# A change to a kernel

A Trainium2 kernel in raw Bass. Each change is traced through the code before it is run; then its result is given, and at the end why.

## The inputs

From the reference program:

~~~python
D_MODEL = 1024
BATCH = 1
SEQ = 1024
DEPTH = 1
DEC_BATCH = 8
DEC_SEQ = 4
PAST_LEN = 8192
PAGE_SIZE = 128
DN_HEADS = 8
DN_HEAD_DIM = 64
DN_WIDTH = DN_HEADS * DN_HEAD_DIM
QKV_DIM = 3 * DN_WIDTH
CONV_W = 4
DN_CHUNK = 64
S5_GROUP_CH = 16
S5_WIDTH = D_MODEL // 2
S5_GROUPS = S5_WIDTH // S5_GROUP_CH
S5_STATE = 64
IN_COLS = QKV_DIM + DN_WIDTH + 2 * DN_HEADS + S5_WIDTH + 2 * D_MODEL
MOE_GROUPS = 4
EXPERTS_PER_GROUP = 8
N_EXPERTS = MOE_GROUPS * EXPERTS_PER_GROUP
TOP_K = 2
EXPERT_FF = 256
RMS_EPS = 1e-6
L2_EPS = 1e-6
kernel_name = 'hybrid_gdn_s5_hmoe_step'
~~~

The reference program's inputs, by name, type and shape:

~~~text
x_prompt: float32 [1, 1024, 1024]
x_sample: float32 [8, 4, 1024]
state_conv: float32 [1, 8, 3, 1536]
state_delta: float32 [1, 8, 8, 64, 64]
state_ssm_re: float32 [1, 8, 32, 64]
state_ssm_im: float32 [1, 8, 32, 64]
norm_mix_w: float32 [1, 1024]
w_in: float32 [1, 1024, 4624]
conv_w: float32 [1, 4, 1536]
a_log: float32 [1, 8]
dt_bias: float32 [1, 8]
head_norm_w: float32 [1, 64]
w_a_up: float32 [1, 512, 1024]
s5_lambda_re: float32 [1, 32, 64]
s5_lambda_im: float32 [1, 32, 64]
s5_log_step: float32 [1, 32]
s5_b_re: float32 [1, 32, 64, 16]
s5_b_im: float32 [1, 32, 64, 16]
s5_c_re: float32 [1, 32, 16, 64]
s5_c_im: float32 [1, 32, 16, 64]
s5_d: float32 [1, 512]
w_glu: float32 [1, 512, 512]
w_b_up: float32 [1, 512, 1024]
w_o: float32 [1, 1024, 1024]
norm_ffn_w: float32 [1, 1024]
w_router_coarse: float32 [1, 1024, 4]
w_router_fine: float32 [1, 1024, 32]
w_expert_up: float32 [1, 32, 1024, 512]
w_expert_down: float32 [1, 32, 256, 1024]
norm_final_w: float32 [1024]
~~~

## The kernel

This version passes the check below. Parts that the changes do not touch are left out, as marked.

~~~python
from contextlib import ExitStack
import concourse.bass as bass
from concourse import mybir
F32 = mybir.dt.float32
I32 = mybir.dt.int32
ALU = mybir.AluOpType
ACT = mybir.ActivationFunctionType
AX = mybir.AxisListType.X
D = 1024
SEQ = 1024
NB, TS = 8, 4
NS = NB * TS
NT = SEQ + NS
KD = D // 128
TT_ = (NT + 127) // 128
# ... lines 16 to 29 left out
NG, EG = 4, 8
E = NG * EG
FF = 256
EPS = 1e-6
RT, STRIP = 96, 32
NSTRIP = RT // STRIP
NSLOT = 128 // STRIP
# ... lines 37 to 42 stand in the diff
TSTRIP = NT // 4
KB0 = TBK // L
ARENA = 50020
# ... lines 46 to 55 left out
def hybrid_step(nc, x_p, x_s, st_conv, st_delta, st_re, st_im, norm_mix, w_in, conv_w, a_log, dt_bias, head_norm,
# ... lines 57 to 60 left out
    with ctx:
        def sb(name, shape, dt=F32):
            return ctx.enter_context(nc.sbuf_tensor(name, shape, dt))
        def dram(name, shape, dt=F32):
            return nc.dram_tensor(name, shape, dt, kind="Internal").ap()
        def sem(name):
            return ctx.enter_context(nc.semaphore(name))
        u_d = dram("u_d", (G, GC, L, KS))
        yg_d = dram("yg_d", (G, GC, L, KS))
        y2_d = dram("y2_d", (SW // 128, 128, NT))
        z_d = dram("z_d", (HP, 128, NT))
        gate_d = dram("gate_d", (2, KD, 128, NT))
        kk_d = dram("kk_d", (HP, 2, NC_, C, C))
        t_d = dram("t_d", (HP, 2, NC_, C, C))
        na_d = dram("na_d", (HP, 2, NC_, HC, HC))
        gc_d = dram("gc_d", (H, SEQ))
        beta_d = dram("beta_d", (H, SEQ))
        gs_d = dram("gs_d", (2, TS, NB, H))
        qs_d = dram("qs_d", (3, TS, NB, DN))
# ... lines 80 to 86 stand in the diff
        head_ones = sb("head_ones", [128, 128])
        head_sel = sb("head_sel", [H, HP, 128])
        later = sb("later", [128, 128])
# ... lines 90 to 95 left out
        def at(off, *dims):
            n = 1
            for d in dims:
                n *= d
            v = arena[:, off:off + n]
            if len(dims) == 2:
                return v.rearrange("p (a b) -> p a b", a=dims[0])
            if len(dims) == 3:
                return v.rearrange("p (a b c) -> p a b c", a=dims[0], b=dims[1])
            return v
# ... lines 106 to 219 left out
        xg = [at(q2 + i * D, D) for i in range(2)]
# ... lines 221 to 226 left out
        yo = [at(o, D) for o in (q2 + 6144 + 4 * RT, q + 9216 + 2336, q + 9216 + 2336 + D)]
# ... lines 228 to 232 left out
        yg = [at(i * D, D) for i in range(2 * TT_)]
# ... lines 234 to 248 left out
        def small(*dims):
            n = 1
            for d in dims:
                n *= d
            off[0] += n
            return at(off[0] - n, *dims)
        lg, lf = small(TT_, NG), small(TT_, NG, EG)
        m4, p4, ohg, sc4 = small(TT_), small(TT_), small(TT_, NG), small(TT_, NG)
        fs, fm, oh8, sc8 = small(TT_, EG), small(TT_, EG), [small(TT_, EG) for _ in range(2)], small(TT_, EG)
        m8, w12, e2 = [small(TT_) for _ in range(2)], [small(TT_) for _ in range(2)], small(TT_)
        E12 = [small(TT_, NG, EG) for _ in range(2)]
        Mt, Pfx, slot, sc32 = small(TT_, E), small(TT_, E), small(TT_, E), small(TT_, E)
        tot, tiles, incl, before, cnt, e_slot = [small(E) for _ in range(6)]
        zero = sb("zero", [128, 128])
        te_i = sb("te_i", [1, NTILE + 1], I32)
        NOV, OWN = NTILE - E, 3
        assert NOV % OWN == 0 and NOV // OWN <= TT_
        SKIP = 8192.0
        pos, y_pos = small(2, TT_), small(TT_)
# ... lines 268 to 274 stand in the diff
        N1 = sb("N1", [128, 4, HP, NC_])
        gcP = sb("gcP", [128, 2, C])
# ... lines 277 to 281 left out
        P = ctx.enter_context(nc.psum_tensor("P", [128, 8, 512], F32))
# ... lines 283 to 288 left out
        s_job = sem("s_job")
        s_jev = sem("s_jev")
        s_6 = sem("s_6")
# ... lines 292 to 367 left out
        s_xr = [sem("s_xr0"), sem("s_xr1")]
        s_x = [sem(f"s_xt{i}") for i in range(3)] + s_z + s_gt + s_xr
# ... lines 370 to 374 left out
        s_h2d = [sem("s_h2d0"), sem("s_h2d1")]
        s_h2s = [s_ygd, s_U]
        H2S = [16 * L * 4, 16 * L]
        s_io = sem("s_io")
# ... lines 379 to 382 left out
        s_zid = sem("s_zid")
        s_sct = sem("s_sct")
        s_idn = sem("s_idn")
        s_idx = sem("s_idx")
        s_te = sem("s_te")
        s_yz = sem("s_yz")
# ... lines 389 to 394 left out
        s_yoa = sem("s_yoa")
        s_yov = sem("s_yov")
        s_yod = [sem(f"s_yod{i}") for i in range(3)]
        s_yg = [sem(f"s_yg{i}") for i in range(3)]
        s_acc = sem("s_acc")
        s_sqf = sem("s_sqf")
        s_yout = sem("s_yout")
        s_yst = [sem("s_yst0"), sem("s_yst1")]
        s_wf = sem("s_wf")
# ... lines 404 to 411 stand in the diff
        s_qsd = [sem("s_qsd0"), sem("s_qsd1")]
        s_inv = sem("s_inv")
# ... lines 414 to 427 left out
        JOBS = [("u", j) for j in range(4)] + [("z", j) for j in range(4)] + [("g", j) for j in range(8)]
        N_JOBS_S5 = len(JOBS)
        J_W, J_Y = 5, 12
        AB = len(JOBS)
# ... lines 432 to 435 left out
        N_JOBS = len(JOBS)
# ... lines 437 to 448 left out
        def rows(i):
            return min(128, NT - 128 * i)
        WORD = [TT_ - 1, TT_ - 2] + list(range(TT_ - 2))
        ORDER = [TT_ - 1] + list(range(TT_ - 1))
        def summed_by_pe(p):
            return p % 2 == 1
# ... lines 455 to 461 left out
        n7_scan = N7_X + N7_Y + 1 + 12 + sum({"q": 1 + 1, "k": 1 + 1 + 2 + 1, "v": 1 + 1 + 1}[k] for k, _ in
                                       JOBS[AB + 1:N_JOBS_QKV]) + 2 * HP
        def N7_R(i):
            return n7_scan + NC_ + 2 * HP + 1 + i + 1
        def expert_tiles(eng, run):
            run(0, E)
            eng.wait_ge(s_te, 1)
            count = eng.value_load(te_i[0:1, NTILE:NTILE + 1], min_val=0, max_val=NTILE)
            for lo in range(E, NTILE, TGROUP):
                with eng.If(count > lo):
                    run(lo, lo + TGROUP)
        def slot_of(i, s):
            return (NSTRIP * i + s) // NSLOT, (NSTRIP * i + s) % NSLOT
        def strip_of(slot):
            return slice(STRIP * slot, STRIP * slot + STRIP)
        def new_chunks(i, lo):
            return range(slot_of(i, 0)[0] if i == lo else slot_of(i - 1, NSTRIP - 1)[0] + 1, slot_of(i, NSTRIP - 1)[0] + 1)
        def chunk_last_tile(c):
            return (NSLOT * c + NSLOT - 1) // NSTRIP
        def whole_rows(i):
# ... lines 482 to 491 stand in the diff
        @block.gpsimd
        def _(pool):
# ... lines 494 to 507 left out
            link(pool.affine_select(out=later[:], in_=later[:], compare_op=ALU.is_ge, fill=0.0, base=-1,
# ... lines 509 to 511 left out
            pool.sem_inc(s_yz, 1)
            for b in range(2):
                link(pool.memset(stage[b].rearrange("p (s k) -> p s k", s=L)[:, 0:L - TS, K5:KS], 0.0))
            pl = Count(pool, s_pool)
# ... lines 516 to 518 left out
            pool.sem_inc(s_HB, 1)
# ... lines 520 to 522 left out
            for hp in range(HP):
# ... lines 524 to 529 left out
                pl(pool.tensor_tensor(KQ[:, hp], KQ[:, hp], DTt, ALU.mult))
# ... lines 531 to 534 left out
            for b in range(2):
                pl(pool.memset(NAz[b], 0.0))
            pool.sem_inc(s_nzz, 1)
            pool.wait_ge(s_jev, N_JOBS)
# ... lines 539 to 542 left out
                    pool.tensor_tensor(ring[c % 2], src[:, :, c, :], N1[:, q, :, c].unsqueeze(2).broadcast_to([128, HP, C]),
                                       ALU.mult).then_inc(s_kb, 1)
                    pool.wait_ge(s_kb, 3 * c + 1 + (KB, VB, KDr).index(ring))
# ... lines 546 to 554 stand in the diff
                pool.wait_ge(s_pos, p + 1)
                if p == TT_ - 1:
                    pool.wait_ge(s_xg[0], 16)
                for j in range(2):
                    pool.indirect_dma_start(x_d, bass.IndirectOffsetOnAxis(pos_i[0:n, j, i:i + 1], 0), h2[p % 2][0:n, :],
                                            None, bounds_check=E * RT - 1, oob_is_err=False).then_inc(s_h2d[p % 2], 16)
                if p == TT_ - 2:
# ... lines 562 to 604 stand in the diff
            def bank6():
                if n6[0]:
                    pe.wait_ge(s_6f, n6[0])
                n6[0] += 1
                return P[:, 6, :]
# ... lines 610 to 614 left out
            def job(n, between=None):
# ... lines 616 to 622 left out
                for k in range(KD):
# ... lines 624 to 631 left out
                    if l:
                        m.then_inc(s_job, 1)
# ... lines 634 to 637 left out
            pe.transpose(bank6()[:, 0:65], PARN[0:65, :], ident[0:65, 0:65]).then_inc(s_6, 1)
            def first_job(j, k0):
# ... lines 640 to 644 left out
                if (j, k0) == (NBK - 1, 4):
                    m.then_inc(s_job, 1)
            for i in range(TT_):
# ... lines 648 to 654 left out
                m.then_inc(s_6, 1)
# ... lines 656 to 664 left out
            def discretized():
# ... lines 666 to 670 left out
                m.then_inc(s_6, 1)
# ... lines 672 to 713 left out
            m.then_inc(s_6, 1)
# ... lines 715 to 779 left out
            def samples(m):
                pe.wait_ge(s_vs, m - AB)
                pe.transpose(bank7()[0:NS, 0:128], VS[:, "qkv".index(JOBS[m][0])].rearrange("p t n -> p (t n)"),
                             ident).then_inc(s_7, 1)
# ... lines 784 to 803 left out
            for n in range(AB, N_JOBS_QKV + 2):
                def between(k):
# ... lines 806 to 822 left out
                    if post1(m) and k == (6 if JOBS[m - 1][0] == "v" and JOBS[m][0] == "q" else
                                          5 if JOBS[m][0] == "k" or m == AB + 1 else 7):
                        pe.wait_ge(s_conv, m - AB)
                        pe.transpose(bank7()[0:3 + 3 * NB, 0:128], CV[:, m % 2, :], ident).then_inc(s_7, 1)
# ... lines 827 to 838 left out
            i.then_inc(s_6, 1)
            for n in range(N_JOBS_QKV + 2, N_JOBS):
                hp = n - N_JOBS_QKV - 2
                def decay_rows(k):
                    if hp < HP and k in (0, 2):
                        q = k // 2
                        pe.matmul(bank6()[:, :], head_sel[:, hp, :], gc_row[0:H, 512 * q:512 * q + 512], start=True,
                                  stop=True).then_inc(s_6, 1)
                job(n, decay_rows)
            def blocks(q):
                hp, c0 = q // 2, 8 * (q % 2)
                pe.wait_ge(s_tb[hp], 32)
                if q == 0:
                    pe.wait_ge(s_jev, N_JOBS)
# ... lines 853 to 859 left out
            def first(q):
                hp, c0 = q // 2, 8 * (q % 2)
# ... lines 862 to 870 left out
            for q in range(2 * HP):
# ... lines 872 to 882 left out
                i.then_inc(s_6, 1)
# ... lines 884 to 902 left out
            for c in range(NC_):
# ... lines 904 to 928 left out
                i.then_inc(s_6, 1)
# ... lines 930 to 945 left out
            i.then_inc(s_6, 1)
# ... lines 947 to 977 left out
            def router(i):
# ... lines 979 to 983 left out
                m.then_inc(s_6, 1)
            def places(i):
# ... lines 986 to 992 left out
                m.then_inc(s_6, 1)
            for b, o0, count in turned_groups:
# ... lines 995 to 1002 left out
                m.then_inc(s_7 if b == 5 else s_6, 1)
            def rows_back(p, o):
                i = WORD[p]
                t = 128 * i - PAIR
                return pe.transpose(P[0:rows(i), 2 * p + o // 4, 128 * (o % 4):128 * (o % 4) + 128],
                                    turned[o][:, t:t + rows(i)], ident)
# ... lines 1009 to 1096 left out
            def down(i):
                pe.wait_ge(s_hat, i + 1)
                pe.wait_ge(s_wd[i % NWE], 16 * (i // NWE + 1))
                if i >= 2:
                    pe.wait_ge(s_yoa, i - 1)
                    pe.wait_ge(s_yov, i - 1)
                b = 2 + 2 * (i % 2)
                rows_of = [hactT[i % 2][:, :, strip_of(s)] for s in range(NSTRIP)]
                for o, n, last in ((0, 512, (0, 1)), (1, FF, (2,))):
                    for k in range(2):
                        for s in range(NSTRIP):
                            m = pe.matmul(P[strip_of(slot_of(i, s)[1]), b + o, 0:n], rows_of[s][:, k, :],
                                          WD[i % NWE][:, k, 512 * o:512 * o + n], start=k == 0, stop=k == 1,
                                          skip_group_check=True)
                        for j, s in enumerate(last):
                            m = pe.matmul(P[strip_of(slot_of(i, NSTRIP)[1]), b + o, FF * j:FF * j + FF], rows_of[s][:, k, :],
                                          WD[i % NWE][:, k, D - FF:D], start=k == 0 and j == 0, stop=k == 1,
                                          skip_group_check=True)
# ... lines 1115 to 1121 stand in the diff
                else:
                    for c in new_chunks(lo, lo):
                        gathered(c)
                for i in range(lo, hi):
                    pe.wait_ge(s_w[i % NWE], up_count(i))
                    pe.wait_ge(s_xgT6, slot_of(i, NSTRIP - 1)[0] + 1)
                    if i >= 2:
                        pe.wait_ge(s_ha, i - 1)
                    for k in range(KD):
                        if k == 4:
                            pe.wait_ge(s_xgT7, slot_of(i, NSTRIP - 1)[0] + 1)
                        rows_of = [xgT[slot_of(i, s)[0] % 3][:, k, strip_of(slot_of(i, s)[1])] for s in range(NSTRIP)]
                        for s in range(NSTRIP):
                            m = pe.matmul(P[strip_of(s), i % 2, 0:384], rows_of[s], WU[i % NWE][:, k, 128:512],
                                          start=k == 0, stop=k == KD - 1, skip_group_check=True)
                        for s in range(NSTRIP):
                            m = pe.matmul(P[RT:128, i % 2, 128 * s:128 * s + 128], rows_of[s], WU[i % NWE][:, k, 0:128],
                                          start=k == 0 and s == 0, stop=k == KD - 1, skip_group_check=True)
                    m.then_inc(s_up, 1)
                    if i + 1 < hi:
                        for c in new_chunks(i + 1, lo):
                            gathered(c)
                    if i > lo:
                        down(i - 1)
                    pe.wait_ge(s_ha, i + 1)
                    bank = bank6()
                    for k in range(2):
# ... lines 1149 to 1154 stand in the diff
            expert_tiles(pe, run)
            pe.wait_ge(s_mix, 2)
            for p, i in enumerate(ORDER):
                if not summed_by_pe(p):
# ... lines 1159 to 1165 stand in the diff
                                      start=False, stop=j == 1)
                m.then_inc(s_job, 1)
        @block.vector
        def _(dve):
            link = Count(dve, s_dve)
            n6 = [0]
            def bank6(b=6):
                n6[0] += 1
                dve.wait_ge(s_6, n6[0])
                return P[:, b, :]
            def read6(ins):
                ins.then_inc(s_6f, 1)
                dve.wait_ge(s_6f, n6[0])
            for d in range(2):
                link(dve.memset(CTp[d], 0.0))
            dve.sem_inc(s_ctz, 1)
            read6(dve.tensor_copy(par[:], bank6()[:, 0:65]))
            def h_tile(i):
# ... lines 1184 to 1186 left out
                dve.wait_ge(s_6, 2 + i)
# ... lines 1188 to 1222 left out
            dve.sem_inc(s_disc, 1)
# ... lines 1224 to 1238 left out
            bk = bank6()
# ... lines 1240 to 1249 left out
            small = (sq[:, 2, :], sq[:, 3, :])
# ... lines 1251 to 1262 left out
            dve.sem_inc(s_Wp, 1)
# ... lines 1264 to 1324 left out
            dve.sem_inc(s_HB, 1)
# ... lines 1326 to 1342 left out
            dve.sem_inc(s_HB, 1)
            dve.sem_inc(s_fin, 2)
            def y_evict(a):
                if a % 2 == 0:
                    bk = bank6()
                else:
                    dve.wait_ge(s_7, N7_X + a // 2 + 1)
                    bk = P[:, 7, :]
                for b in range(2):
                    g = 2 * a + b
                    ins = dve.scalar_tensor_tensor(Y5[:, g, :], U[:, g, :], Dt[:, g:g + 1], bk[:, b * KS:(b + 1) * KS],
# ... lines 1354 to 1417 left out
            for n in QSTEPS:
# ... lines 1419 to 1421 left out
                if post1(m):
# ... lines 1423 to 1427 left out
                    dve.wait_ge(s_raw, m - AB)
                    sa = acc[:, SEQ:NT].rearrange("p (n t) -> p n t", n=NB)
                    for i in range(1, 4):
# ... lines 1431 to 1433 left out
                        ins = dve.scalar_tensor_tensor(sa, sr[:, :, i:i + TS], wcol, sa, ALU.mult, ALU.add)
# ... lines 1435 to 1437 left out
                    dve.wait_ge(s_conv, m - AB)
# ... lines 1439 to 1442 left out
                if n == AB + 8:
# ... lines 1444 to 1451 left out
                    dve.sem_inc(s_px, 1)
# ... lines 1453 to 1468 left out
            bk = bank6().rearrange("p (q a b c) -> p q a b c", q=4, a=HP, b=2)
# ... lines 1470 to 1493 left out
            dve.sem_inc(s_inv, 1)
# ... lines 1495 to 1517 left out
            for q in range(2 * HP):
                c0 = 8 * (q % 2)
# ... lines 1520 to 1532 left out
            for c in range(NC_):
# ... lines 1534 to 1536 left out
                bk = bank6()
                dve.tensor_tensor(S2[(c + 1) % 2].rearrange("p a b -> p (a b)"), Sd.rearrange("p a b -> p (a b)"),
                                  bk[:, 0:HP * DH], ALU.add).then_inc(s_S, 1)
                dve.wait_ge(s_S, c + 2)
                dve.sem_inc(s_6f, 1)
# ... lines 1542 to 1544 left out
                if n == 6 * TS - 1:
                    dve.sem_inc(s_so, 1)
# ... lines 1547 to 1551 left out
            dve.sem_inc(s_os, 1)
# ... lines 1553 to 1569 left out
            dve.sem_inc(s_mix, 1)
            link(dve.memset(lg, 0.0))
            link(dve.memset(lf, 0.0))
            def h2_tile(p):
                n = rows(WORD[p])
                read6(dve.tensor_copy(h2T[p % 2][:, 0:4, 0:n], bank6().rearrange("p (k t) -> p k t", k=4)[:, :, 0:n]))
            def router(p):
                i = WORD[p]
                n = rows(i)
                bk = bank6()
# ... lines 1580 to 1586 stand in the diff
            link(dve.memset(Pfx[:, 0, :], 0.0))
            link(dve.tensor_tensor_scan(columns, ones[:], ones[:], -1.0, ALU.mult, ALU.add))
            def first_largest(o, v, top, scratch, highest, n):
                link(dve.scalar_tensor_tensor(scratch, v, top, desf[:, 0:n], ALU.is_equal, ALU.mult))
                link(dve.tensor_reduce(highest, scratch, AX, ALU.max))
                link(dve.tensor_scalar(o, scratch, highest, None, ALU.is_equal))
            def choose(p):
                i = WORD[p]
                c = slice(i, i + 1)
                group, chosen = ohg[:, i, :], sc32[:, 0, :].rearrange("p (g e) -> p g e", g=NG)
                link(dve.tensor_reduce(m4[:, c], lg[:, i, :], AX, ALU.max))
                first_largest(group, lg[:, i, :], m4[:, c], sc4[:, i, :], e2[:, c], NG)
                link(dve.tensor_tensor(chosen, lf[:, i], group.unsqueeze(2).broadcast_to([128, NG, EG]), ALU.mult))
                link(dve.tensor_reduce(fs[:, i, :], chosen.rearrange("p g e -> p e g"), AX, ALU.add))
                link(dve.tensor_reduce(m8[0][:, c], fs[:, i, :], AX, ALU.max))
                first_largest(oh8[0][:, i, :], fs[:, i, :], m8[0][:, c], sc8[:, i, :], e2[:, c], EG)
# ... lines 1603 to 1615 left out
            def places(p):
                i = WORD[p]
                bk = bank6()
                link(dve.tensor_scalar(sc32[:, 0, :], bk[:, 0:E], float(RT), SKIP, ALU.is_ge, ALU.mult))
                ins = dve.tensor_tensor(slot[:, i, :], bk[:, 0:E], e_slot, ALU.add)
# ... lines 1621 to 1633 left out
                dve.tensor_copy(pos_i[:, :, i], pos[:, :, i]).then_inc(s_pos, 1)
                dve.wait_ge(s_pos, p + 1)
            g = lambda t: t.rearrange("p t g e -> p t (g e)")
            def added(p):
# ... lines 1638 to 1641 left out
                dve.wait_ge(s_xr[p % 2], 16 + 16 * (p // 2 + 1))
                dve.tensor_tensor(x1[0:n, i, :].rearrange("p (a b) -> p a b", a=2), P[0:n, b:b + 2, :],
                                  xr[p % 2][0:n, :].rearrange("p (a b) -> p a b", a=2), ALU.add).then_inc(s_x1, 1)
            def normalised(p):
# ... lines 1646 to 1652 left out
                if p >= 2:
                    dve.wait_ge(s_h2d[p % 2], 32 * (p // 2))
# ... lines 1655 to 1726 left out
            def result_rows(j):
# ... lines 1728 to 1736 left out
                link(dve.tensor_copy(ypos_i[:, j, :], y_pos))
            def gathered(c):
                bk = bank6() if c > 0 else bank6(first_banks[0])
                if c >= 3:
                    dve.wait_ge(s_up, chunk_last_tile(c - 3) + 1)
                dve.tensor_copy(xgT[c % 3][:, 0:4].rearrange("p a b -> p (a b)"), bk).then_inc(s_xgT6, 1)
                dve.wait_ge(s_xgT6, c + 1)
                dve.sem_inc(s_6f, 1)
            def down(i):
                dve.wait_ge(s_dn, i + 1)
                last = strip_of(slot_of(i, NSTRIP)[1])
                for s in range(NSTRIP):
                    c, slot_ = slot_of(i, s)
                    if c >= 3:
                        dve.wait_ge(s_yod[c % 3], 16 * (c // 3))
                    m = dve.tensor_copy(yo[c % 3][strip_of(slot_), D - FF:D],
                                        P[last, 2 + 2 * (i % 2) + s // 2, FF * (s % 2):FF * (s % 2) + FF])
# ... lines 1754 to 1760 stand in the diff
                for i in range(lo, hi):
                    if i + 1 < hi:
                        for c in new_chunks(i + 1, lo):
                            gathered(c)
                    dve.wait_ge(s_ga, i + 1)
                    dve.tensor_tensor(hact[i % 2][0:RT].rearrange("n (k p) -> n p k", k=2), gact[i % 2][0:RT].rearrange("n (p k) -> n p k", k=2),
                                      P[0:RT, i % 2, 128:384].rearrange("n (p k) -> n p k", k=2), ALU.mult).then_inc(s_ha, 1)
# ... lines 1768 to 1776 left out
                    if i == 4:
                        dve.sem_inc(s_te, 1)
                    if i == 6:
                        for p in range(1, TT_, 2):
                            for j in range(2):
                                m = dve.tensor_scalar(DG[:, 2 * (p // 2) + j, :], ident, w12[j][:, ORDER[p]:ORDER[p] + 1], None,
                                                      ALU.mult)
                        m.then_inc(s_mix, 1)
                    if i > lo:
                        down(i - 1)
                    bk = bank6()
# ... lines 1788 to 1800 stand in the diff
                                         ALU.add).then_inc(s_acc, 1)
            def normed(p):
                i = ORDER[p]
                n = rows(i)
# ... lines 1805 to 1809 left out
                o = bank_sum(p).rearrange("p a b -> p (a b)") if summed_by_pe(p) else x1[0:n, i, :]
# ... lines 1811 to 1818 left out
        def _(act):
# ... lines 1820 to 1845 left out
            def evacuate(n, func):
                act.wait_ge(s_job, n + 1)
                o = stage_free()
                b = NBK * (n % 2)
                act.activation(blocks3(o[:, 0:NT]), P[:, b:b + NBK, 0:TBK], func).then_inc(s_jev, 1)
# ... lines 1851 to 1876 left out
            def u_job(n):
                act.wait_ge(s_job, n + 1)
# ... lines 1879 to 1890 left out
            bk = bank7()
# ... lines 1892 to 1896 left out
            bk = bank7().rearrange("p (q a c) -> p q a c", q=4, a=8)
# ... lines 1898 to 1908 left out
            act.sem_inc(s_CT, 1)
# ... lines 1910 to 1913 left out
            act.sem_inc(s_ud, 64)
# ... lines 1915 to 1945 left out
            bk = bank7()
            link(act.activation(FINO[:, 0:2, :].rearrange("p a b -> p (a b)"), bk[:, 0:256], ACT.Copy))
            read7(act.activation(FINO[0:GA, 2:4, :].rearrange("p a b -> p (a b)"), bk[0:GA, 256:512], ACT.Copy))
            act.sem_inc(s_fin, 2)
# ... lines 1950 to 1952 left out
            for j in range(4):
# ... lines 1954 to 1958 left out
                act.sem_inc(s_glu, 1)
# ... lines 1960 to 1966 left out
            act.sem_inc(s_free, 3)
            act.wait_ge(s_abp, 32)
            act.wait_ge(s_job, AB + 1)
# ... lines 1970 to 1978 left out
            act.wait_ge(s_jev, AB + 1)
            act.sem_inc(s_ab2, 1)
# ... lines 1981 to 2018 left out
            for n in QSTEPS:
                m = n - 1
                if post1(m):
# ... lines 2022 to 2026 left out
                    act.wait_ge(s_job, m + 1)
# ... lines 2028 to 2038 left out
                    act.wait_ge(s_raw, m - AB)
                m = n - 2
                if post1(m):
                    kind, hp = JOBS[m]
                    if kind == "v":
                        src, func = ACC[m % 2], ACT.Silu
                        act.wait_ge(s_conv, m - AB)
# ... lines 2046 to 2051 left out
                    act.activation(VS[:, "qkv".index(kind)].rearrange("p t n -> p n t"),
                                   src[:, SEQ:NT].rearrange("p (n t) -> p n t", n=NB), func).then_inc(s_vs, 1)
                    act.wait_ge(s_vs, m - AB)
# ... lines 2055 to 2062 left out
                if n == AB + 7:
# ... lines 2064 to 2068 left out
                    act.sem_inc(s_pair, 2)
                if post1(n - 1) and JOBS[n - 1][0] != "v" and not (post1(n - 2) and JOBS[n - 2][0] == "v"):
                    act.preload_act_table_set("silu_and_others")
                if post1(m):
                    bk = bank7()
# ... lines 2074 to 2077 left out
                if post1(m) and JOBS[m][0] != "v":
                    act.wait_ge(s_conv, m - AB)
# ... lines 2080 to 2093 left out
                if post1(m):
                    bk = bank7()
# ... lines 2096 to 2119 left out
            def w_chunk(c):
                act.activation(wT[c % 2].rearrange("p a b -> p (a b)"), bank7()[:, 0:HP * C], ACT.Copy, scale=-1.0).then_inc(s_wT, 1)
                act.wait_ge(s_wT, c + 1)
                act.sem_inc(s_7f, 1)
# ... lines 2124 to 2196 left out
            def gathered(c):
                bk = bank7() if c > 0 else bank7(first_banks[1])
                if c >= 3:
                    act.wait_ge(s_up, chunk_last_tile(c - 3) + 1)
                act.activation(xgT[c % 3][:, 4:8].rearrange("p a b -> p (a b)"), bk, ACT.Copy).then_inc(s_xgT7, 1)
                act.wait_ge(s_xgT7, c + 1)
                act.sem_inc(s_7f, 1)
            def down(i):
                act.wait_ge(s_dn, i + 1)
                wide = P[:, 2 + 2 * (i % 2):4 + 2 * (i % 2), :].rearrange("p a b -> p (a b)")
                for h, c in whole_rows(i):
                    if c >= 3:
# ... lines 2209 to 2218 stand in the diff
                for i in range(lo, hi):
                    act.wait_ge(s_up, i + 1)
                    if i >= 2:
                        act.wait_ge(s_ha, i - 1)
                    for s in range(NSTRIP):
                        h = slice(STRIP * s, STRIP * s + STRIP)
                        act.activation(gact[i % 2][h, 0:128], P[RT:128, i % 2, 128 * s:128 * s + 128], ACT.Silu)
                    act.activation(gact[i % 2][0:RT, 128:FF], P[0:RT, i % 2, 0:128], ACT.Silu).then_inc(s_ga, 1)
                    if i + 1 < hi:
                        for c in new_chunks(i + 1, lo):
                            gathered(c)
# ... lines 2230 to 2236 stand in the diff
                n = rows(i)
                a = 4 * (p % 2)
                if summed_by_pe(p):
                    act.wait_ge(s_job, N_JOBS + p // 2 + 1)
                    o = bank_sum(p).rearrange("p a b -> p (a b)")
                else:
                    act.wait_ge(s_acc, p // 2 + 1)
# ... lines 2244 to 2248 left out
                act.activation(st[0:n, a + 2:a + 3], st[0:n, a:a + 1], ACT.Sqrt, scale=1.0 / D,
                               bias=cst[0:n, 0:1]).then_inc(s_sqf, 1)
        @block.sync
        def _(sp):
            def weights(n):
                if n >= NWR:
                    sp.wait_ge(s_job, n - NWR + 1)
# ... lines 2256 to 2260 left out
            for i in range(TT_):
                src = x_p[0, 128 * i:128 * i + 128, :] if i < 8 else x_s.rearrange("b t d -> (b t) d")
                sp.dma_start(xt[i][0:rows(i), :], src).then_inc(s_x[i], 16)
# ... lines 2264 to 2287 left out
            def cleared(rows_, count):
                sp.wait_ge(s_yz, 1)
                sp.dma_start(rows_.rearrange("(p t) d -> p (t d)", p=RT).rearrange("p (a b) -> p a b", b=128),
                             zero[0:RT].unsqueeze(1).broadcast_to([RT, count * D // RT // 128, 128])).then_inc(s_yz, 16)
            for n in range(8, J_Y + 3):
                weights(n)
                if 9 <= n < 9 + X_PARTS:
                    part = E * RT // X_PARTS
# ... lines 2296 to 2309 left out
            for d, (os_, op) in enumerate(((re_s, re_p), (im_s, im_p))):
                sp.dma_start(os_[0].rearrange("n (a b) p -> (n a) (b p)", b=2), FINO[:, d, :]).then_inc(s_out, 16)
                sp.dma_start(op[0, 0].rearrange("(a b) p -> a (b p)", b=2), FINO[0:GA, 2 + d, :]).then_inc(s_out, 16)
            for n in range(N_JOBS_S5, N_JOBS_QKV):
                weights(n)
# ... lines 2315 to 2324 stand in the diff
                    sp.dma_start(beta_d, Gb[H:2 * H, 0:SEQ]).then_inc(s_gcd, 16)
                    for q, rows_ in enumerate((G1[0:H], Gb[H:2 * H])):
                        for t in range(TS):
                            sp.dma_start(gs_d[q, t].rearrange("n h -> h n"), rows_[:, SEQ + t:NT:TS],
# ... lines 2329 to 2359 left out
            def lower(q):
                hp, c0 = q // 2, 8 * (q % 2)
                for b in range(2):
                    sp.dma_start(NAz[q % 2][64 * b + HC:64 * b + C, :, 0:HC],
                                 na_d[hp, b, c0:c0 + 8].rearrange("c i j -> i c j")).then_inc(s_naz[q % 2], 16)
# ... lines 2365 to 2370 left out
            sp.wait_ge(s_jev, N_JOBS)
# ... lines 2372 to 2418 left out
            for p, i in enumerate(WORD):
                if p >= 2:
# ... lines 2421 to 2426 stand in the diff
                    sp.dma_start(WRr[:, :, NG:NG + E], w_rf[0].rearrange("(p k) n -> p k n", p=128)).then_inc(s_wb, 16)
                    expert_up(0, 0)
                    expert_down(0, 0)
                    expert_down(1, 1)
                if p >= 1:
                    t = WORD[p - 1]
                    sp.wait_ge(s_h2, p)
                    sp.dma_start(h2_d[128 * t:128 * t + rows(t), :], h2[(p - 1) % 2][0:rows(t), :]).then_inc(s_h2s[(p - 1) % 2], 16)
            sp.wait_ge(s_half, HALF)
            expert_up(1, 1)
# ... lines 2437 to 2444 stand in the diff
                e = i if i < E else sp.value_load(te_i[0:1, i:i + 1], min_val=0, max_val=E - 1)
                expert_up(e, b)
# ... lines 2447 to 2451 left out
            expert_up(2, 2)
            sp.wait_ge(s_xgT6, 1)
# ... lines 2454 to 2469 stand in the diff
                sp.wait_ge(s_out4[b], STORED[b] + 16 * ((TT_ + 3 - b) // 4))
            for sm in s_cvo:
                sp.wait_ge(sm, sent[sm])
            sp.wait_ge(s_zid, 16)
# ... lines 2474 to 2477 left out
_OUTS = [(1, SEQ, D), (NB, TS, D), (1, 1, 3, QKV), (1, 1, H, DH, DH), (1, 1, G, P5), (1, 1, G, P5),
# ... lines 2479 to 2494 left out
~~~

## The check

Each version is built for the chip and then run in the instruction-level simulator with its race detector on. The run must end, and the outputs must be finite and agree with the reference within bounds. A version can fail by a data race, a semaphore race, a deadlock, NaN or inf, wrong values, a read of memory that it has not written, or a refusal by the build. The simulator fills memory that was never written with NaN and refuses most reads of bytes that still belong to an earlier tile. The race detector takes semaphore waits and drains, with what follows from them, as order. Queue order serves between TensorE's matmuls and transposes, except in the row-tile case below; on another engine it does not order a compute instruction's write after an earlier compute instruction's read, whatever the distance. It also counts as data races, when nothing orders them, two engines on one PSUM bank and 32-partition quadrant, reads included; two matmuls from different row tiles of one tiling mode into one bank and quadrant; and two Pool instructions in which different Q7 cores both read or both write the same 16 partitions, the cores being counted from each operand's start partition. A wait on an engine's compute instruction covers its earlier compute instructions. Most reads of SBUF or PSUM bytes last written under another tensor's name are refused, padding included.

## Change 1, to the kernel above

~~~diff
--- before.py
+++ after.py
@@ -37,6 +37,8 @@
 TGROUP = NSLOT
 NTILE = E + TGROUP * -(-((2 * NT + E * (RT - 1)) // RT - E) // TGROUP)
 NCHUNK = NTILE * RT // 128
+NFIRST = E * RT // 128
+NTP = 128 * TT_
 CONV_ROWS = 4 * 12
 NBK = 3
 TBK = NT // NBK
@@ -80,7 +82,7 @@
         h2_d = dram("h2_d", (NT, D))
         x_d = dram("x_d", (E * RT, D))
         idx_d = dram("idx_d", (NTILE * RT, 1))
-        y_d = dram("y_d", (NTILE * RT, D))
+        y_d = dram("y_d", (2, NTP, D))
         os_d = dram("os_d", (TS, NB, DN))
         shift_id = sb("shift_id", [128, 128 + (L - 1) * GC])
         ident = shift_id[:, 0:128]
@@ -268,7 +270,8 @@
         pos_i, ypos_i, idx_i, tok_i, des_i = [small(n).bitcast(I32) for n in (2 * TT_, 2 * TT_, NCHUNK, TT_, NTILE)]
         pos_i = pos_i.rearrange("p (a b) -> p a b", a=2)
         ypos_i = ypos_i.rearrange("p (a b) -> p a b", a=2)
-        tokf, desf, tilef, idx_n, o_te = small(TT_), small(EG), small(NTILE), small(128)[0:NCHUNK], small(NOV)
+        tokg_i = small(NCHUNK).bitcast(I32)
+        tokf, desf, tilef, idx_n, o_te = small(2, TT_), small(EG), small(NTILE), small(128)[0:NCHUNK], small(NOV)
         assert off[0] <= ARENA, off[0]
         PX = sb("PX", [128, 4, 2, C])
         columns, in_first, in_second = [PX[:, i].rearrange("p a b -> p (a b)") for i in range(3)]
@@ -404,8 +407,8 @@
         s_out4 = s_yst + [s_wo, s_wf]
         STORED = (0, 0, 16, 16)
         GDEPTH = 5
-        s_yg5 = s_yg + s_h2d
-        GATHERED = [0, 0, 0] + [32 * ((TT_ + 1 - b) // 2) for b in range(2)]
+        s_yg5 = s_yg + s_xr
+        GATHERED = [0, 0, 0] + [16 + 16 * ((TT_ + 1 - b) // 2) for b in range(2)]
         s_hat = sem("s_hat")
         s_xgT6 = sem("s_xgT6")
         s_xgT7 = sem("s_xgT7")
@@ -482,10 +485,8 @@
             c, first = slot_of(i, 0)
             parts = ([(0, 96)], [(96, 128), (0, 64)], [(64, 128), (0, 32)], [(32, 64), (64, 128)])[i % NSLOT]
             return [(slice(a, b), c + (a < STRIP * first)) for a, b in parts]
-        def chunks_done(i):
-            return [c for c in sorted({slot_of(i, s)[0] for s in range(NSTRIP)}) if chunk_last_tile(c) == i]
         heads = [slice(64 * b, 64 * b + 64) for b in range(2)]
-        X_PARTS, Z_PARTS = 4, 8
+        X_PARTS, SPARE = 4, 4.0 * NTP
         EARLY = NWE
         sent = {}
         block = ctx.enter_context(nc.Block())
@@ -546,9 +547,17 @@
             pool.wait_ge(s_mix, 1)
             pl(pool.iota(tok_i[:], pattern=[[128, TT_]], base=0, channel_multiplier=1))
             pl(pool.iota(des_i[:], pattern=[[1, NTILE]], base=0, channel_multiplier=0))
-            pl(pool.memset(idx_n[:], 0.0))
+            pl(pool.memset(idx_n[:], SPARE))
             pool.sem_inc(s_io, 1)
-            pool.wait_ge(s_yz, 1 + 16 * (X_PARTS + Z_PARTS))
+            pool.wait_ge(s_yz, 1 + 16 * X_PARTS)
+            def slots_taken(p):
+                i = WORD[p]
+                n = rows(i)
+                if p == 0:
+                    pool.wait_ge(s_zid, 16)
+                for j in range(2):
+                    pool.indirect_dma_start(idx_d, bass.IndirectOffsetOnAxis(pos_i[0:n, j, i:i + 1], 0), tokf[0:n, j, i:i + 1],
+                                            None, bounds_check=E * RT - 1, oob_is_err=False).then_inc(s_sct, 16)
             for p, i in enumerate(WORD):
                 n = rows(i)
                 pool.wait_ge(s_h2, p + 1)
@@ -562,43 +571,49 @@
                     for b in range(2):
                         pool.wait_ge(s_h2d[b], 32 * ((TT_ - b) // 2))
                     pool.dma_start(xg_first, x_d[0:128, :]).then_inc(s_xg[0], 16)
+                if p < TT_ - 1:
+                    slots_taken(p)
             for b in range(2):
                 pool.wait_ge(s_h2d[b], 32 * ((TT_ + 1 - b) // 2))
             def further_rows():
-                pool.wait_ge(s_zid, 16)
+                pool.wait_ge(s_idx, 1)
                 for b in range(2):
                     pool.wait_ge(s_h2s[b], H2S[b] + 16 * ((TT_ + 1 - b) // 2))
                 for i in range(TT_):
                     n = rows(i)
                     for j in range(2):
                         pool.indirect_dma_start(idx_d, bass.IndirectOffsetOnAxis(ypos_i[0:n, j, i:i + 1], 0),
-                                                tokf[0:n, i:i + 1], None).then_inc(s_sct, 16)
+                                                tokf[0:n, j, i:i + 1], None).then_inc(s_sct, 16)
+                pool.wait_ge(s_idx, 2)
+            def rows_out(c):
+                i = chunk_last_tile(c)
                 pool.wait_ge(s_idx, 1)
+                pool.wait_ge(s_yoa, i + 1)
+                pool.wait_ge(s_yov, i + 1)
+                pool.indirect_dma_start(y_d.rearrange("j t d -> (j t) d"), bass.IndirectOffsetOnAxis(idx_i[:, c:c + 1], 0),
+                                        yo[c % 3], None, bounds_check=2 * NTP - 1, oob_is_err=False
+                                        ).then_inc(s_yod[c % 3], 16)
             def run(lo, hi):
                 if lo == E:
                     further_rows()
-                for c in range(slot_of(lo, 0)[0], slot_of(hi, 0)[0]):
+                c0, c1 = slot_of(lo, 0)[0], slot_of(hi, 0)[0]
+                behind = min(4, c1 - c0)
+                for c in range(c0, c1):
                     if c >= 2:
                         pool.wait_ge(s_xgT7, c - 1)
                         pool.wait_ge(s_xgT6, c - 1)
                     if 0 < c and lo < E:
                         pool.dma_start(xg[c % 2], x_d[128 * c:128 * c + 128, :]).then_inc(s_xg[c % 2], 16)
                     elif lo >= E:
-                        pool.indirect_dma_start(xg[c % 2], None, h2_d, bass.IndirectOffsetOnAxis(idx_i[:, c:c + 1], 0)
+                        pool.indirect_dma_start(xg[c % 2], None, h2_d, bass.IndirectOffsetOnAxis(tokg_i[:, c:c + 1], 0)
                                                 ).then_inc(s_xg[c % 2], 16)
-                for b in range(3):
-                    pool.wait_ge(s_yod[b], 16 * (slot_of(hi, 0)[0] // 3))
+                    if c == 1:
+                        slots_taken(TT_ - 1)
+                    if c - behind >= c0:
+                        rows_out(c - behind)
+                for c in range(c1 - behind, c1):
+                    rows_out(c)
             expert_tiles(pool, run)
-            for p, i in enumerate(ORDER):
-                n = rows(i)
-                if p >= GDEPTH and summed_by_pe(p - GDEPTH):
-                    pool.wait_ge(s_job, N_JOBS + (p - GDEPTH) // 2 + 1)
-                elif p >= GDEPTH:
-                    pool.wait_ge(s_acc, (p - GDEPTH) // 2 + 1)
-                for j in range(2):
-                    pool.indirect_dma_start(yg[2 * i + j][0:n], None, y_d,
-                                            bass.IndirectOffsetOnAxis(ypos_i[0:n, j, i:i + 1], 0)
-                                            ).then_inc(s_yg5[p % GDEPTH], 16)
         @block.tensor
         def _(pe):
             n6, n7 = [0], [0]
@@ -1115,7 +1130,7 @@
                 m.then_inc(s_dn, 1)
             def run(lo, hi):
                 if lo == E:
-                    pe.wait_ge(s_idn, 16)
+                    pe.wait_ge(s_idn, 32)
                     pe.transpose(bank6()[:, 0:NCHUNK], idx_n[:], ident[0:NCHUNK, 0:NCHUNK]).then_inc(s_6, 1)
                 if lo == 0:
                     first_gathered()
@@ -1149,6 +1164,9 @@
                         m = pe.transpose(bank[:, RT * k:RT * k + RT], hact[i % 2][0:RT, 128 * k:128 * k + 128],
                                          ident[0:RT, 0:RT])
                     m.then_inc(s_6, 1)
+                    if i == 1:
+                        pe.wait_ge(s_idn, 16)
+                        pe.transpose(bank6()[:, 0:NFIRST], idx_n[0:NFIRST], ident[0:NFIRST, 0:NFIRST]).then_inc(s_6, 1)
                 down(hi - 1)
                 pe.wait_ge(s_yoa, hi)
                 pe.wait_ge(s_yov, hi)
@@ -1159,7 +1177,7 @@
                     continue
                 for o in range(2):
                     pe.matmul(bank_sum(p)[:, o, :], ident, x1[:, i, 512 * o:512 * o + 512], start=True, stop=False)
-                pe.wait_ge(s_yg5[p % GDEPTH], GATHERED[p % GDEPTH] + 32 * (p // GDEPTH + 1))
+                pe.wait_ge(s_yg5[p % GDEPTH], GATHERED[p % GDEPTH] + 16 * (p // GDEPTH + 1))
                 for j in range(2):
                     for o in range(2):
                         m = pe.matmul(bank_sum(p)[:, o, :], DG[:, 2 * (p // 2) + j, :], yg[2 * i + j][:, 512 * o:512 * o + 512],
@@ -1580,7 +1598,8 @@
                 link(dve.tensor_copy(lg[0:n, i, :], bk[0:n, 0:NG]))
                 read6(dve.tensor_copy(lf[0:n, i].rearrange("p a b -> p (a b)"), bk[0:n, NG:NG + E]))
             dve.wait_ge(s_io, 1)
-            link(dve.tensor_copy(tokf, tok_i[:]))
+            link(dve.tensor_copy(tokf[:, 0, :], tok_i[:]))
+            link(dve.tensor_scalar(tokf[:, 1, :], tokf[:, 0, :], float(NTP), None, ALU.add))
             link(dve.tensor_copy(tilef, des_i[:]))
             link(dve.tensor_scalar(desf, tilef[:, 0:EG], -1.0, float(EG), ALU.mult, ALU.add))
             link(dve.tensor_scalar(e_slot, tilef[:, 0:E], float(RT), None, ALU.mult))
@@ -1754,7 +1773,13 @@
                 m.then_inc(s_yov, 1)
             def run(lo, hi):
                 if lo == E:
-                    read6(dve.tensor_copy(idx_i[:], bank6()[:, 0:NCHUNK]))
+                    bk = bank6()[:, 0:NCHUNK]
+                    token = sc32.rearrange("p a b -> p (a b)")[:, 0:NCHUNK]
+                    link(dve.tensor_scalar(token, bk, float(NTP), -float(NTP), ALU.is_ge, ALU.mult))
+                    link(dve.tensor_tensor(token, token, bk, ALU.add))
+                    link(dve.tensor_scalar(token, token, float(NT - 1), None, ALU.min))
+                    link(dve.tensor_copy(tokg_i[:], token))
+                    read6(dve.tensor_copy(idx_i[:], bk))
                     dve.sem_inc(s_idx, 1)
                 for c in new_chunks(lo, lo):
                     gathered(c)
@@ -1788,13 +1813,16 @@
                     dve.tensor_copy(hactT[i % 2].rearrange("p a b -> p (a b)"), bk[:, 0:2 * RT]).then_inc(s_hat, 1)
                     dve.wait_ge(s_hat, i + 1)
                     dve.sem_inc(s_6f, 1)
+                    if i == 1:
+                        read6(dve.tensor_copy(idx_i[:, 0:NFIRST], bank6()[:, 0:NFIRST]))
+                        dve.sem_inc(s_idx, 1)
                 down(hi - 1)
             expert_tiles(dve, run)
             dve.wait_ge(s_wf, 16)
             def combine(p):
                 i = ORDER[p]
                 n = rows(i)
-                dve.wait_ge(s_yg5[p % GDEPTH], GATHERED[p % GDEPTH] + 32 * (p // GDEPTH + 1))
+                dve.wait_ge(s_yg5[p % GDEPTH], GATHERED[p % GDEPTH] + 16 * (p // GDEPTH + 1))
                 o = x1[0:n, i, :]
                 link(dve.scalar_tensor_tensor(o, yg[2 * i][0:n], w12[0][0:n, i:i + 1], o, ALU.mult, ALU.add))
                 dve.scalar_tensor_tensor(o, yg[2 * i + 1][0:n], w12[1][0:n, i:i + 1], o, ALU.mult,
@@ -2209,10 +2237,6 @@
                         act.wait_ge(s_yod[c % 3], 16 * (c // 3))
                     m = act.activation(yo[c % 3][h, 0:D - FF], wide[h, 0:D - FF], ACT.Copy)
                 m.then_inc(s_yoa, 1)
-                for c in chunks_done(i):
-                    act.wait_ge(s_yoa, i + 1)
-                    act.wait_ge(s_yov, i + 1)
-                    act.dma_start(y_d[128 * c:128 * c + 128, :], yo[c % 3]).then_inc(s_yod[c % 3], 16)
             def run(lo, hi):
                 for c in new_chunks(lo, lo):
                     gathered(c)
@@ -2230,7 +2254,6 @@
                     if i > lo:
                         down(i - 1)
                 down(hi - 1)
-            act.wait_ge(s_yz, 1 + 16 * (X_PARTS + Z_PARTS))
             expert_tiles(act, run)
             act.preload_act_table_set("sqrt_and_others")
             for p, i in enumerate(ORDER):
@@ -2315,10 +2338,6 @@
                 if n == AB:
                     sp.dma_start(abp[:, 0:1], a_log.rearrange("a h -> h a")).then_inc(s_abp, 16)
                     sp.dma_start(abp[:, 1:2], dt_bias.rearrange("a h -> h a")).then_inc(s_abp, 16)
-                if AB < n <= AB + Z_PARTS:
-                    part = (NTILE - E) * RT // Z_PARTS
-                    first = RT * E + part * (n - AB - 1)
-                    cleared(y_d[first:first + part], part)
                 if n == AB + 3:
                     sp.wait_ge(s_ab, 4)
                     sp.dma_start(gc_d, gc_row[0:H, :]).then_inc(s_gcd, 16)
@@ -2421,6 +2440,9 @@
                     sp.wait_ge(s_x1, p - 1)
                 src = x_p[0, 128 * i:128 * i + 128, :] if i < 8 else x_s.rearrange("b t d -> (b t) d")
                 sp.dma_start(xr[p % 2][0:rows(i), :], src).then_inc(s_xr[p % 2], 16)
+                if p == 0:
+                    sp.wait_ge(s_io, 1)
+                    sp.dma_start(idx_d.rearrange("(t p) a -> t (p a)", p=128), idx_n[:]).then_inc(s_zid, 16)
                 if p == 1:
                     sp.dma_start(WB, norm_ffn.broadcast_to([128, D])).then_inc(s_wb, 16)
                     sp.dma_start(WRr[:, :, 0:NG], w_rc[0].rearrange("(p k) n -> p k n", p=128)).then_inc(s_wb, 16)
@@ -2437,8 +2459,6 @@
             t = WORD[TT_ - 1]
             sp.wait_ge(s_h2, TT_)
             sp.dma_start(h2_d[128 * t:128 * t + 128, :], h2[(TT_ - 1) % 2]).then_inc(s_h2s[(TT_ - 1) % 2], 16)
-            sp.wait_ge(s_io, 1)
-            sp.dma_start(idx_d.rearrange("(t p) a -> t (p a)", p=128), idx_n[:]).then_inc(s_zid, 16)
             def expert(i):
                 b = i % NWE
                 sp.wait_ge(s_up, i - NWE + 1)
@@ -2454,16 +2474,31 @@
             sp.wait_ge(s_xgT7, 1)
             expert_down(2, 2)
             def run(lo, hi):
+                if lo == 0:
+                    sp.wait_ge(s_sct, 16 * 2 * TT_)
+                    sp.dma_start(idx_n[0:NFIRST], idx_d[0:E * RT].rearrange("(t p) a -> t (p a)", p=128)).then_inc(s_idn, 16)
                 if lo == E:
-                    sp.wait_ge(s_sct, 16 * 2 * TT_)
+                    sp.wait_ge(s_idx, 1)
+                    sp.wait_ge(s_sct, 16 * 4 * TT_)
                     sp.dma_start(idx_n[:], idx_d.rearrange("(t p) a -> t (p a)", p=128)).then_inc(s_idn, 16)
                 for i in range(max(lo, EARLY), hi):
                     expert(i)
                 if hi == E:
                     sp.dma_start(WF, norm_final.rearrange("(a d) -> a d", a=1).broadcast_to([128, D])).then_inc(s_wf, 16)
+                for b in range(3):
+                    sp.wait_ge(s_yod[b], 16 * (slot_of(hi, 0)[0] // 3))
             expert_tiles(sp, run)
+            def rows_back(p):
+                i = ORDER[p]
+                n = rows(i)
+                sp.dma_start(at(2 * i * D, 2, D)[0:n], y_d[:, 128 * i:128 * i + n, :].rearrange("j p d -> p j d")
+                             ).then_inc(s_yg5[p % GDEPTH], 16)
+            for p in range(GDEPTH):
+                rows_back(p)
             for p, i in enumerate(ORDER):
                 sp.wait_ge(s_yout, p + 1)
+                if p + GDEPTH < TT_:
+                    rows_back(p + GDEPTH)
                 dst = y_p[0, 128 * i:128 * i + 128, :] if i < 8 else y_s.rearrange("b t d -> (b t) d")
                 sp.dma_start(dst, yout[p % 4][0:rows(i), :]).then_inc(s_out4[p % 4], 16)
             for b in range(4):
~~~

### Trace

1. Hunks in order.
- Constants: `NFIRST`, `NTP`. `y_d` becomes `(2, NTP, D)`.
- Arena: adds `tokg_i`; `tokf` becomes (2, TT_).
- `s_yg5` takes `s_xr` instead of `s_h2d`, with new `GATHERED`. `Z_PARTS` and `chunks_done` go; `SPARE` comes.
- Pool: `idx_n` is filled with `SPARE`, and the `s_yz` target drops. `slots_taken`, `rows_out` and an extra `s_idx` wait are added; the end-of-run `s_yod` waits and the final gather go.
- PE: extra transpose at `i == 1`; `s_idn` 32 for the overflow; 16 per result gather.
- DVE: second half of `tokf`, the token decode, `idx_i[:, 0:NFIRST]`, and the combine wait.
- ACT: loses the `y_d` stores and its `s_yz` wait.
- SP: drops the `y_d` clearing, moves the `idx_d` fill to `p == 0`, reads `idx_d` twice, waits on `s_yod`, and issues `rows_back`.

2. Numbers. NT = 1056 and TT_ = 9. 5152 // 96 = 53, and 53 − 32 = 21, rounded up to 24, so NTILE = 56. NCHUNK = 42, NFIRST = 24, NTP = 1152, SPARE = 4608. `idx_d` has 5376 = 42·128 rows, and its first 3072 give 24·128, so both rearranges fit `idx_n` ([42, 128]). The arena grows by 42 + 9 = 51 words against `assert off[0] <= ARENA`; the starting `off` is left out, so the total cannot be formed.

3. Filling `idx_d`. SP at `p == 0` does `sp.wait_ge(s_io, 1)`, then the DMA with `s_zid`. Could this stall a producer of `s_io`? Pool raises it after `s_mix` 1, which DVE raises before the router. The printed SP work after that point (`xr`, `WB`, router weights, `h2_d`) serves steps after `s_mix`. DVE lines 1553 to 1569 are left out; no printed line closes a cycle. The source `idx_n` is memset under `pl` before `s_io`.

4. `slots_taken(p)`. At p = 0 Pool waits `s_zid` 16, so the scatters follow the fill. `pos_i` and `tokf` are covered by `pool.wait_ge(s_pos, p + 1)`, since DVE wrote `tokf` earlier. Overflowing tokens carry SKIP 8192 and are dropped against bound 3071. Calls 0 to 7 run in the loop, call 8 at `c == 1`, giving 18·16 = 288 on `s_sct`.

5. First read-back. SP waits `s_sct` 288, the full count of everything issued. Can `further_rows` increments help meet it? No: Pool first waits `s_idx` 1, which follows `s_idn` 16, which follows that SP wait. Overwriting `idx_n[0:NFIRST]` is after the fill's read, through `s_zid` to `s_sct`. PE waits `s_idn` 16 at tile 1 with weights 0, 1 and 2 already issued; Pool reaches `c == 1` with no `s_xgT` wait. No cycle there.

6. Bank 6 order. PE at i = 1: chunks for tile 2, `down(0)`, the `hactT` transposes, then the [24,128] to [128,24] transpose. DVE: `gathered`, `down(0)`, the `hactT` copy with `s_6f`, then `read6` of the index. The counters agree, and `bank6()` on PE waits `s_6f`, so no PSUM overlap. `read6` waits for its copy before `dve.sem_inc(s_idx, 1)`.

7. `rows_out` in the first run: `behind` = 4. At c = 4 Pool issues chunk 4 and then `rows_out(0)`, waiting for `s_yoa`, `s_yov` ≥ 2. `down(1)` on PE comes in iteration 2, after chunks for tile 3 (strips 9 to 11, chunk 2), which are already issued. In general, the iteration that runs `down` on the last tile of chunk c−4 has gathered at most strip 4c−5, chunk c−2. Does `yo` reuse lock up? Chunk c−1 needs `s_yod` from chunk c−4, issued at Pool step c; it depends only on the above. A middle trip, c = 12: `rows_out(8)` needs tile (35)//3 = 11, so 12; tile 13's strips reach 41, chunk 10. Tail: chunks 20 to 23 need up to 32, supplied by `down(hi - 1)`. No deadlock.

8. Contents of `rows_out`. All 128 rows of `yo` are complete by both waits: ACT's columns 0:768, DVE's 768:1024. Padding rows carry 4608, above the bound 2303, and are dropped by `oob_is_err=False`. A token row goes to j·1152 + t, matching the flattened `y_d`. Scatters in flight hit distinct rows; the Trainium skill's DMA page demands unique indices within one DMA, and only dropped indices repeat.

9. Overflow run. `further_rows` writes `idx_d` after `s_idx` 1, so after SP's first read. SP waits 16·4·9 = 576 = 288 + 288, then refills `idx_n` after `s_idx` 1, hence after PE's first transpose. DVE rewrites all of `idx_i`: could chunks 20 to 23 still use it? SP's first run ended with `s_yod` ≥ 128 on each of three semaphores, and its second `s_idn` increment follows, then PE, then DVE. That closes the overwrite.

10. Token decode. 4608 gives 3456, clamped to 1055; 1152 + t gives t; t stays. `sc32` flattened is 288 wide, enough for 42. Each step is linked, takes at most one PSUM input, and `s_6f` is withheld until `read6`. Pool's `s_idx` 2 precedes both `tokg_i` and the later columns of `idx_i`. Group 32 to 36 covers chunks 24 to 26, `behind` = 3, all stored after issue; SP then expects 9·16 each, which matches.

11. Removed waits. ACT's `s_yz` wait guarded `y_d` stores it no longer makes. Pool's 1 + 64 still covers the four `x_d` parts. The drain on `s_yod` reappears on SP before `rows_back`.

12. Results. `s_yod` is complete before `rows_back`, the ordering the DMA page asks for: a dependent DMA waits for the full semaphore count. Every token has both ranks stored, in first or overflow tiles; rows 1056 up are not read, since tile 8 takes n = 32. The destination `at(2*i*D, 2, D)` is exactly `yg[2i]`, `yg[2i+1]`. Old contents of that arena stretch are finished because `s_yod` follows the last `down` by ACT and DVE. Semaphores: `s_xr[0]` ends at 16 + 5·16 = 96 and `s_xr[1]` at 16 + 4·16 = 80, as `GATHERED` says. The second use, p + 5, follows `s_yout` p + 1, which follows the wait for p, so no two increments compete.

13. Weighing. The riskiest new access is Pool's scatter through `idx_i` while DVE later rewrites it; SP's `s_yod` wait before `s_idn` 32 closes it. The unseen arena total and SP's earlier `s_io` wait remain as modest doubts. The printed lines order every new access traced, so the forecast is that the check is met.

Verdict before the run: it passes the check (chance of passing: 80 in 100).

### Result

The version deadlocked.

~~~text
DeadlockException: Deadlock detected!
simulate(): machine quiescent with 58 timeline(s) still parked — deadlock:
  core 0 I-10036: parked on SemWait { wait: SyncWait { sync_type: semaphore, id: 231, ant_name: Some("s_yg0"), wait_mode: sem_ge_imm, wait_value: Some(32), wait_reg: None }, receive_overhead_ns: 29 }
  core 0 I-13656: parked on SemWait { wait: SyncWait { sync_type: semaphore, id: 114, ant_name: Some("s_dve"), wait_mode: sem_ge_imm, wait_value: Some(903), wait_reg: None }, receive_overhead_ns: 7 }
[cut]
~~~

## Trying a fix

The message shows a wait for `s_dve` 903 and one for `s_yg0` 32. `link` counts `s_dve` while the program is built. The change put four `link` calls in the vector `run` under `lo == E`, which `expert_tiles` emits inside `eng.If(count > lo)`. If that branch is skipped, as it likely is here, the built count is four above the semaphore, so a `link` in `combine` waits forever. `s_yout` then stays at 0, SP never issues `rows_back(5)`, and PE at p = 5 waits for 16·(5 // 5 + 1) = 32 on `s_yg0`. The repair can order the four steps without a count that is used after the branch. `s_idx` serves: it stands at 1, the steps make it 5 and the closing `sem_inc` 6, which Pool must await instead of 2.

~~~diff
--- before.py
+++ after.py
@@ -585,5 +585,5 @@
                         pool.indirect_dma_start(idx_d, bass.IndirectOffsetOnAxis(ypos_i[0:n, j, i:i + 1], 0),
                                                 tokf[0:n, j, i:i + 1], None).then_inc(s_sct, 16)
-                pool.wait_ge(s_idx, 2)
+                pool.wait_ge(s_idx, 6)
             def rows_out(c):
                 i = chunk_last_tile(c)
@@ -1776,8 +1776,12 @@
                     bk = bank6()[:, 0:NCHUNK]
                     token = sc32.rearrange("p a b -> p (a b)")[:, 0:NCHUNK]
-                    link(dve.tensor_scalar(token, bk, float(NTP), -float(NTP), ALU.is_ge, ALU.mult))
-                    link(dve.tensor_tensor(token, token, bk, ALU.add))
-                    link(dve.tensor_scalar(token, token, float(NT - 1), None, ALU.min))
-                    link(dve.tensor_copy(tokg_i[:], token))
+                    dve.tensor_scalar(token, bk, float(NTP), -float(NTP), ALU.is_ge, ALU.mult).then_inc(s_idx, 1)
+                    dve.wait_ge(s_idx, 2)
+                    dve.tensor_tensor(token, token, bk, ALU.add).then_inc(s_idx, 1)
+                    dve.wait_ge(s_idx, 3)
+                    dve.tensor_scalar(token, token, float(NT - 1), None, ALU.min).then_inc(s_idx, 1)
+                    dve.wait_ge(s_idx, 4)
+                    dve.tensor_copy(tokg_i[:], token).then_inc(s_idx, 1)
+                    dve.wait_ge(s_idx, 5)
                     read6(dve.tensor_copy(idx_i[:], bk))
                     dve.sem_inc(s_idx, 1)
~~~

With or without the branch, `s_dve` now equals its built count after `expert_tiles`, so `combine` can proceed and release `s_yout`. The `s_idx` increments are serial on the vector engine, and waits for 1 stay satisfied; no semaphore or arena space is added. The remaining risk is in the tail that the deadlock hid: the left-out order of `combine` and `normed` against `rows_back`, which now needs `s_yout`, and final values. That is a modest risk. Chance of passing: 77 in 100.

The patched version passed the check.

The pass confirms that `s_dve` fell short of its built count. It does not show the four steps executing: had the branch been taken, its four links would have brought `s_dve` to the built count, so the branch was skipped. The new `s_idx` waits and Pool's 6 therefore went untested, and the patched version was not run on a chip. The patch cures the fault and gives up nothing: its wait for 5 keeps an order that `link` had, which `read6` also supplies. A semaphore of their own would serve too.

## Why change 1 failed

A count kept while the program is built advances for every instruction written, also inside a run-time `If`, while the semaphore advances only when the branch runs. A later wait that is reached also when the branch is skipped then falls short, unless the skipped path makes up the same amount. Before the change DVE's overflow branch began with only `read6` and a `sem_inc` on `s_idx`, so its printed lines left `s_dve` alone. A chip would hang as well (not run): the Trainium skill's page on debugging hangs lists unsatisfiable semaphore waits as a cause.

The trace in hindsight. Step 10 went wrong. It closed the four `link(...)` calls with "Each step is linked", taking the link as a local order without asking what it does to `s_dve` when the group does not run. Steps 9 and 10 traced the overflow group only as executed; `with eng.If(count > lo):` was not tried as false. Step 12 then took each `s_yout` increment as certain to come, and step 13 did not name the skipped branch among its doubts.

The printed code showed the danger: `link = Count(dve, s_dve)`, links inside `if lo == E:`, and another link in `combine` after `expert_tiles(dve, run)`. With 2·1056 = 2112 placements over 32 experts, 66 on average against RT = 96, a skipped branch was the natural case to trace. The bank 6 count also advances in the branch, but no printed DVE or PE code calls `bank6` after the groups.

The waits checked in steps 3 to 9 are not contradicted by the message, and the patched version passed with them unchanged; those of step 9 inside the overflow group did not run, so the pass says nothing of them.

To carry over. When instructions are added inside a run-time `If`, trace the branch as not taken and check that no semaphore whose targets are counted at build time, like `s_dve` behind `link`, is incremented there and waited on afterwards where the skipped path also arrives, unless that path adds the same amount.
